# A change to a kernel

A Trainium2 kernel in Tile for eight cores. Each change is traced through the code before it is run; then its result is given, and at the end why.

## The inputs

From the reference program:

~~~python
D_MODEL = 2048
BATCH = 1
SEQ = 256
DEPTH = 2
HEAD_DIM = 128
N_HEADS = D_MODEL // HEAD_DIM
BRANCH_WIDTH = N_HEADS * HEAD_DIM
DSWA_PATTERNS = ((128, 1), (512, 4), (2048, 16))
N_GROUPS = 3
DSWA_QBLOCK = 128
MOBA_BLOCK = 256
MOBA_TOPK = 3
MOBA_QCHUNK = 16
N_MIXERS = 2
N_A = (DEPTH + 1) // 2
N_B = DEPTH // 2
A_IN_WIDTH = (3 * N_GROUPS + 1) * BRANCH_WIDTH
B_IN_WIDTH = 4 * BRANCH_WIDTH
EPS = 1e-6
NEG = -1e30
kernel_name = "hybrid_dilated_moba_adaln_trunk"
_drawn_inputs = setup_float32
def setup_float32(seed: int = 0) -> dict:
    key = jax.random.key(0)
    ks = jax.random.split(key, 10)
    f32 = jnp.float32
    x = jax.random.normal(ks[0], (BATCH, SEQ, D_MODEL), f32)
    c = jax.random.normal(ks[1], (BATCH, D_MODEL), f32)
    norm_w = 1.0 + 0.02 * jax.random.normal(ks[2], (DEPTH, D_MODEL), f32)
    mod_w = jax.random.normal(ks[3], (DEPTH, D_MODEL, 3 * D_MODEL), f32) * (0.5 * D_MODEL ** -0.5)
    mod_b = 0.02 * jax.random.normal(ks[4], (DEPTH, 3 * D_MODEL), f32)
    a_w_in = jax.random.normal(ks[5], (N_A, D_MODEL, A_IN_WIDTH), f32) * D_MODEL ** -0.5
    a_w_out = jax.random.normal(ks[6], (N_A, BRANCH_WIDTH, D_MODEL), f32) * BRANCH_WIDTH ** -0.5
    b_w_in = jax.random.normal(ks[7], (N_B, D_MODEL, B_IN_WIDTH), f32) * D_MODEL ** -0.5
    b_w_out = jax.random.normal(ks[8], (N_B, BRANCH_WIDTH, D_MODEL), f32) * BRANCH_WIDTH ** -0.5
    final_norm_w = 1.0 + 0.02 * jax.random.normal(ks[9], (D_MODEL,), f32)
    return {"x": x, "c": c, "norm_w": norm_w, "mod_w": mod_w, "mod_b": mod_b,
            "a_w_in": a_w_in, "a_w_out": a_w_out, "b_w_in": b_w_in, "b_w_out": b_w_out,
            "final_norm_w": final_norm_w}
def setup_float32(seed=0):
    import zlib
    import numpy as np
    out = dict(_drawn_inputs(seed))
    spreads = {}
    factors = {'norm_w': 8.0, 'mod_b': 4.903, 'final_norm_w': 2.791}
    for name, (base, spread) in spreads.items():
        noise = np.random.default_rng([zlib.crc32(name.encode()), seed]).standard_normal(out[name].shape)
        drawn = base * np.exp(spread * noise) if base else spread * noise
        out[name] = __import__('jax').numpy.asarray(drawn.astype(out[name].dtype))
    for name, factor in factors.items():
        out[name] = (out[name] * factor).astype(out[name].dtype)
    return out
def setup_inputs():
    return {k: jnp.asarray(v).astype(jnp.bfloat16) for k, v in setup_float32(0).items()}
~~~

## The kernel

This version passes the check below.

~~~python
import numpy as np
import concourse.bass as bass
from concourse import mybir
BF = mybir.dt.bfloat16
F32 = mybir.dt.float32
F16 = mybir.dt.float16
FR = mybir.dt.float32r
ET = mybir.EngineType
WINDOW = 5
ALU = mybir.AluOpType
ACTF = mybir.ActivationFunctionType
AX = mybir.AxisListType
P = 128
S = 256
D = 2048
KT = D // P
SCALE = 128 ** -0.5
EPS = 1e-6
ALL = ("core_a", "core_b", "hbm")
def input_shard_spec():
    return {
        "a_w_out": (None, None, ALL),
        "b_w_out": (None, None, ALL),
        "final_norm_w": (ALL,),
    }
def _tables():
    q = np.arange(P)[:, None]
    k = np.arange(P)[None, :]
    big = np.float32(-1e32)
    def tab(dist, ok):
        return np.where(ok, -dist.astype(np.float32), big).astype(np.float32)
    d0 = q - k
    d1 = q + P - k
    cols = []
    for dil in (1, 4, 16):
        cols.append(tab(d0, (d0 >= 0) & (d0 % dil == 0)))
    for dil, win in ((1, 128), (4, 512), (16, 2048)):
        cols.append(tab(d1, (d1 <= win) & (d1 % dil == 0)))
        cols.append(tab(d0, (d0 >= 0) & (d0 % dil == 0)))
    cols.append(tab(d0, d0 >= 0))
    cols.append(tab(d1, d1 >= 0))
    cols.append(tab(d0, d0 >= 0))
    table = np.concatenate(cols, axis=1).astype(np.float32)
    slopes = np.exp2(-8.0 * np.arange(1, 17, dtype=np.float32) / 16).astype(np.float32)
    import ml_dtypes
    return table.astype(ml_dtypes.bfloat16), np.tile(slopes[None, :] / SCALE, (P, 1)).astype(np.float32)
def kernel(tc, ins, outs):
    nc = tc.nc
    out = outs[0]
    G = [list(range(8))]
    x_d, c_d, nw_d, mw_d, mb_d = ins["x"], ins["c"], ins["norm_w"], ins["mod_w"], ins["mod_b"]
    awi, awo, bwi, bwo, fw_d = ins["a_w_in"], ins["a_w_out"], ins["b_w_in"], ins["b_w_out"], ins["final_norm_w"]
    table_np, slopes_np = _tables()
    tab_d = nc.inline_tensor(table_np, "bias_table")
    slp_d = nc.inline_tensor(slopes_np, "slope_table")
    idn_d = nc.inline_tensor(np.eye(P, dtype=np.float32), "ident_table")
    pid = nc.partition_id()
    mine = bass.ds(pid * 256, 256)
    with (
        tc.sbuf_pool(name="cst", bufs=1) as cst,
        tc.sbuf_pool(name="wts", bufs=1) as wts,
        tc.sbuf_pool(name="act", bufs=1) as act,
        tc.sbuf_pool(name="rcv", bufs=1) as rcv,
        tc.sbuf_pool(name="wrk", bufs=2) as wrk,
        tc.psum_pool(name="ps", bufs=1) as ps,
    ):
        def acc(shape, dt=F32, name="acc"):
            return ps.tile(shape, dt, tag="acc", bufs=3, name=name)
        def misc(shape, dt=F32, name="misc"):
            return ps.tile(shape, dt, tag="misc", bufs=2, name=name)
        m1r = [rcv.tile([P, 8, 2, n], F32, name=f"m1r{n}") for n in (4, 12)]
        s1r = rcv.tile([P, 8, 2], F32, name="s1r")
        oa = [rcv.tile([P, 8, S], F16, name=f"oa{h}") for h in range(2)]
        xa = [rcv.tile([P, 8, S + 2], F16, name=f"xa{h}") for h in range(2)]
        ssr = rcv.tile([P, 8, 2], F32, name="ssr")
        bufs = [*m1r, s1r, *oa, *xa, ssr]
        with tc.collective(replica_groups=G, shared_outs=[b[:] for b in bufs], sems=12) as cc, tc.manual_schedule(engines={ET.PE, ET.Pool, ET.SP}):
            sems = list(cc.sems)
            def gather(dst, src, pat="R p f -> S p R f"):
                sem = sems.pop(0)
                inc = cc.remote_dma_broadcast_einops(dst, src, remote_sem=sem, repeat=pat)
                cc.wait_inc(sem, inc, acquire=[dst])
            loads = []
            def ld(dst, src):
                ins = nc.sync.dma_start(out=dst, in_=src)
                if len(loads) >= WINDOW:
                    tc.add_manual_dep(ins.ins, loads[-WINDOW].ins.name, mybir.DependencyInfo(mybir.DependencyClass.Sync, mybir.DependencyReason.DATA), reason="load window")
                loads.append(ins)
            c2 = cst.tile([KT, P], BF, name="c2")
            nc.scalar.dma_start(out=c2[:], in_=c_d[:, :].rearrange("o (t p) -> (o t) p", p=P))
            idf = cst.tile([P, P], F32, name="idf")
            nc.scalar.dma_start(out=idf[:], in_=idn_d[:, :])
            prm = cst.tile([P, P], BF, name="prm")
            xt = [act.tile([P, D], BF, tag="T4", bufs=4, name=f"x{t}") for t in range(2)]
            for t in range(2):
                ld(xt[t][:], x_d[0, t * P:(t + 1) * P, :])
            xnT = [act.tile([P, 8, S], BF, tag="T4", bufs=4, name=f"xnT{i}") for i in range(2)]
            mw0 = mw_d[0].rearrange("(t p) n -> p t n", p=P)[:, bass.ds(pid * 2, 2)]
            mod0 = [wts.tile([P, 2, 2, n], BF, tag=f"M{i}", name=f"mod0{i}") for i, n in enumerate((512, 1536))]
            def load_mod0(i, t, a):
                lo, n = ((0, 512), (512, 1536))[i]
                ld(mod0[i][:, t, a], mw0[:, t, a * D + lo:a * D + lo + n])
            awv = awi[0].rearrange("(kt p) (a n) -> p kt a n", p=P, a=10)
            wqk = {}
            def load_wqk(k):
                if k % 2 == 0:
                    wqk[k // 2] = wts.tile([P, 2, 6, 256], BF, tag="W", bufs=6, name="wqk")
                for qk in range(2):
                    ld(wqk[k // 2][:, k % 2, qk::2], awv[:, k, qk:9:3, mine])
            for t in range(2):
                for a in range(2):
                    load_mod0(0, t, a)
            ld(prm[0:96, :], mb_d[:, :].rearrange("l (t p) -> (l t) p", p=P))
            ld(prm[96:128, :], nw_d[:, :].rearrange("l (t p) -> (l t) p", p=P))
            for k in range(2):
                load_wqk(k)
            for t in range(2):
                for a in range(2):
                    load_mod0(1, t, a)
            for k in range(2, KT):
                load_wqk(k)
            early = tc.manual_schedule(engines={ET.Activation, ET.DVE})
            early.__enter__()
            onf = cst.tile([P, P], F32, name="onf")
            nc.vector.memset(onf[:], 1.0)
            mhalf = cst.tile([P, 2], F32, name="mhalf")
            nc.gpsimd.memset(mhalf[:], -0.5)
            onb = cst.tile([P, 1], BF, name="onb")
            nc.vector.memset(onb[:], 1.0)
            ss = cst.tile([P, 2, 2], F32, name="ss")
            nc.vector.memset(ss[:], 0.0)
            idb = cst.tile([P, P], BF, name="idb")
            nc.vector.tensor_copy(idb[:], idf[:])
            idh = cst.tile([P, P], F16, name="idh")
            nc.vector.tensor_copy(idh[:], idf[:])
            cth = wrk.tile([KT, P], F32, tag="f", bufs=5, name="cth")
            nc.scalar.activation(out=cth[:], in_=c2[:], func=ACTF.Tanh, scale=0.5)
            chf = wrk.tile([KT, P], F32, tag="f", bufs=5, name="chf")
            nc.vector.tensor_scalar(out=chf[:], in0=c2[:], scalar1=0.5, scalar2=None, op0=ALU.mult)
            cs = wrk.tile([KT, P], F32, tag="f", bufs=5, name="cs")
            nc.vector.scalar_tensor_tensor(out=cs[:], in0=cth[:], scalar=1.0, in1=chf[:], op0=ALU.add, op1=ALU.mult)
            cps = misc([P, KT], F32, "cps")
            nc.tensor.transpose(cps[:], cs[:], idf[0:KT, 0:KT])
            cond = cst.tile([P, KT, 2], F16, name="cond")
            nc.vector.tensor_copy(cond[:, :, 0], cps[:])
            nc.vector.tensor_tensor(out=cond[:, :, 1], in0=cps[:], in1=cond[:, :, 0], op=ALU.subtract)
            condo = cst.tile([P, 2, 2], F16, name="condo")
            nc.vector.tensor_copy(condo[:], cond[:, bass.ds(pid * 2, 2)])
            hT = act.tile([P, KT, S], F16, name="hT")
            junk = hT[:].rearrange("p k s -> p (k s)")
            tps = [acc([P, 8, S], BF, f"tp{i}") for i in range(2)]
            nc.scalar.activation(out=junk[:, 0:1024], in_=xt[0][:, 0:1024], func=ACTF.Square, accum_out=ss[:, 0, 0:1])
            for t in range(2):
                for k in range(KT):
                    nc.tensor.transpose(tps[k // 8][:, k % 8, t * P:(t + 1) * P], xt[t][:, k * P:(k + 1) * P], idb[:])
            prt = cst.tile([P, P], F32, name="prt")
            nc.scalar.activation(out=junk[:, 2048:3072], in_=xt[1][:, 0:1024], func=ACTF.Square, accum_out=ss[:, 1, 0:1])
            for t in range(2):
                nc.vector.tensor_tensor_reduce(out=junk[:, 2048 * t + 1024:2048 * t + 2048], in0=xt[t][:, 1024:2048], in1=xt[t][:, 1024:2048], scale=1.0, scalar=0.0, op0=ALU.mult, op1=ALU.add, accum_out=ss[:, t, 1:2])
            g0 = cst.tile([P, KT], F32, name="g0")
            s0c = cst.tile([P, KT], F32, name="s0c")
            def mod0_send(i):
                n = (4, 12)[i]
                mp = misc([P, 2, n, 2], F32, f"mp{i}")
                for a in range(2):
                    for j in range(n):
                        for t in range(2):
                            nc.tensor.matmul(mp[:, a, j], lhsT=mod0[i][:, t, a, j * P:(j + 1) * P], rhs=condo[:, t], start=t == 0, stop=t == 1)
                m1s = cst.tile([P, 2, n], F32, name=f"m1s{i}")
                nc.vector.tensor_reduce(out=m1s[:], in_=mp[:], axis=AX.X, op=ALU.add)
                gather(m1r[i][:].rearrange("p r a n -> p r (a n)"), m1s[:].rearrange("p a n -> p (a n)"))
            def mod0_recv(i):
                lo, n = ((0, 4), (4, 12))[i]
                mv = cst.tile([P, 2, n], F32, name=f"m1v{i}")
                nc.vector.tensor_reduce(out=mv[:], in_=m1r[i][:].rearrange("p r a n -> p a n r"), axis=AX.X, op=ALU.add)
                pv = prt[:, 0:32].rearrange("p (a n) -> p a n", a=2)[:, :, lo:lo + n]
                nc.vector.tensor_tensor(out=mv[:], in0=mv[:], in1=pv, op=ALU.add)
                nc.vector.scalar_tensor_tensor(out=g0[:, lo:lo + n], in0=mv[:, 1], scalar=1.0, in1=prt[:, 96 + lo:96 + lo + n], op0=ALU.add, op1=ALU.mult)
                nc.vector.tensor_copy(s0c[:, lo:lo + n], mv[:, 0])
            def xT_copy(q):
                nc.vector.tensor_copy(xnT[q // 2][:, q % 2 * 4:q % 2 * 4 + 4], tps[q // 2][:, q % 2 * 4:q % 2 * 4 + 4])
            r1 = cst.tile([P, 2], F32, name="r1")
            nc.vector.tensor_reduce(out=r1[:], in_=ss[:], axis=AX.X, op=ALU.add)
            nc.vector.tensor_scalar(out=r1[:], in0=r1[:], scalar1=1.0 / D, scalar2=EPS, op0=ALU.mult, op1=ALU.add)
            nc.gpsimd.tensor_tensor(out=r1[:], in0=r1[:], in1=mhalf[:], op=ALU.pow)
            mod0_send(0)
            xT_copy(0)
            def spread(r, name):
                rb = misc([P, S], F32, f"ps_{name}")
                for t in range(2):
                    nc.tensor.matmul(rb[:, t * P:(t + 1) * P], lhsT=r[:, t:t + 1].to_broadcast([P, P]), rhs=idf[:], start=True, stop=True)
                w = cst.tile([P, S], F32, name=name)
                nc.scalar.copy(out=w[:], in_=rb[:])
                return w
            r1b = spread(r1, "r1b")
            pps = misc([P, P], BF, "pps")
            nc.tensor.transpose(pps[:], prm[:], idb[:])
            nc.scalar.copy(out=prt[:], in_=pps[:])
            for q in range(1, 4):
                xT_copy(q)
            slp = cst.tile([P, 2], F32, name="slp")
            ld(slp[:], slp_d[:, bass.ds(pid * 2, 2)])
            tab = act.tile([P, 1536], BF, tag="T4", bufs=4, name="tab")
            ld(tab[:], tab_d[:, :])
            zw = []
            for i in range(2):
                w = act.tile([P, 8, 256], BF, tag="T4", bufs=4, name=f"zw{i}")
                zw.append(w)
                ld(w[:], awv[:, 8 * i:8 * i + 8, 9, mine])
            wv = []
            for k in range(KT):
                w = wts.tile([P, 3, 256], BF, tag="V", bufs=16, name="wv")
                wv.append(w)
                ld(w[:], awv[:, k, 2:9:3, mine])
            def convert(k):
                res = []
                for j in range(2):
                    w = wts.tile([P, 3, 256], FR, tag="wr", bufs=5, name="wr")
                    s = wqk[k // 2][:, k % 2, 3 * j:3 * j + 3]
                    if j == 0:
                        nc.vector.tensor_copy(w[:], s)
                    else:
                        nc.scalar.copy(out=w[:, 0], in_=s[:, 0])
                        nc.gpsimd.tensor_copy(w[:, 1:3], s[:, 1:3])
                    res.append(w)
                return res
            qkp = [acc([P, 2, 2, S], F32, f"qkp{g}") for g in range(3)]
            bias = [cst.tile([P, 1536], F32, name=f"bias{h}") for h in range(2)]
            wrs = {0: convert(0)}
            mod0_recv(0)
            for k in range(KT):
                h32 = wrk.tile([P, S], F32, tag="f", bufs=5, name="h32")
                nc.vector.scalar_tensor_tensor(out=h32[:], in0=xnT[k // 8][:, k % 8], scalar=g0[:, k:k + 1], in1=r1b[:], op0=ALU.mult, op1=ALU.mult)
                hr = wrk.tile([P, S], FR, tag="hr", bufs=3, name="hr")
                nc.scalar.activation(out=hr[:], in_=h32[:], func=ACTF.Identity, bias=s0c[:, k:k + 1])
                nc.scalar.activation(out=hT[:, k], in_=h32[:], func=ACTF.Identity, bias=s0c[:, k:k + 1])
                if k + 1 < KT and k + 1 not in wrs:
                    wrs[k + 1] = convert(k + 1)
                wr = wrs.pop(k)
                for b in range(6):
                    g, qk = b // 2, b % 2
                    for h in range(2):
                        nc.tensor.matmul(qkp[g][:, qk, h], lhsT=wr[b // 3][:, b % 3, h * P:(h + 1) * P], rhs=hr[:], start=k == 0 and h == 0, stop=k == KT - 1 and h == 1)
                if k == 1:
                    mod0_send(1)
                if k == 3:
                    mod0_recv(1)
                if k in (11, 13):
                    h = (k - 11) // 2
                    nc.scalar.activation(out=bias[h][:], in_=tab[:], func=ACTF.Copy, scale=slp[:, h:h + 1])
            early.__exit__(None, None, None)
            mvec = [mw_d[l].rearrange("(kt p) n -> p kt n", p=P)[:, :, bass.ds(pid * 256 + off, 256)] for l, off in ((0, 4096), (1, 0), (1, 2048), (1, 4096))]
            mr = {}
            def load_mr(i):
                w = wts.tile([P, 12, 256], BF, tag="W", bufs=6, name="mr")
                mr[i] = w
                u = 12 * i
                while u < min(12 * i + 12, 64):
                    n = min(16 - u % 16, 12 * i + 12 - u)
                    ld(w[:, u - 12 * i:u - 12 * i + n], mvec[u // 16][:, u % 16:u % 16 + n])
                    u += n
            for i in range(4):
                load_mr(i)
            xs = act.tile([P, 2, 256], BF, name="xs")
            ld(xs[:], x_d[0].rearrange("(t p) n -> p t n", p=P)[:, :, mine])
            fwb = cst.tile([P, 256], BF, name="fwb")
            ld(fwb[:], fw_d[:].unsqueeze(0).to_broadcast([P, 256]))
            woa = wts.tile([P, KT, 256], BF, tag="M1", name="woa")
            for i in range(2):
                ld(woa[:, 8 * i:8 * i + 8], awo[0].rearrange("(kt p) n -> p kt n", p=P)[:, 8 * i:8 * i + 8])
            bwv = bwi[0].rearrange("(kt p) (a n) -> p kt a n", p=P, a=4)
            wb = {}
            for k in [2 * r + ct for ct in range(2) for r in range(8)]:
                wb[k] = wts.tile([P, 4, 256], BF, tag="V", bufs=16, name="wb")
                ld(wb[k][:], bwv[:, k, :, mine])
            wob = []
            for i in range(2):
                w = wts.tile([P, 8, 256], BF, tag="W", bufs=6, name="wob")
                wob.append(w)
                ld(w[:], bwo[0].rearrange("(kt p) n -> p kt n", p=P)[:, 8 * i:8 * i + 8])
            for i in range(4, 6):
                load_mr(i)
            zp = misc([P, 2, S], F32, "zpA")
            def z_proj(ks):
                for k in ks:
                    for h in range(2):
                        nc.tensor.matmul(zp[:, h], lhsT=zw[k // 8][:, k % 8, h * P:(h + 1) * P], rhs=hT[:, k], start=k == 0 and h == 0, stop=k == KT - 1 and h == 1)
            z_proj(range(KT))
            qkT, qkL = [], []
            for g in range(3):
                w = act.tile([P, 2, 2, S], F16, tag="qkT", bufs=3, name=f"qkT{g}")
                wl = act.tile([P, 2, 2, S], F16, tag="qkL", bufs=3, name=f"qkL{g}")
                for a in range(2):
                    nc.scalar.copy(out=w[:, a], in_=qkp[g][:, a])
                    nc.vector.tensor_tensor(out=wl[:, a], in0=qkp[g][:, a], in1=w[:, a], op=ALU.subtract)
                qkT.append(w)
                qkL.append(wl)
            def softmax(sp, bias_ap, n, name):
                sb = act.tile([P, n], F32, tag="T4", bufs=4, name=f"sb_{name}")
                mx = wrk.tile([P, 1], F32, tag="mx", name=f"mx_{name}")
                nc.vector.tensor_tensor_reduce(out=sb[:], in0=sp, in1=bias_ap, scale=1.0, scalar=-3.0e38, op0=ALU.add, op1=ALU.max, accum_out=mx[:])
                nm = wrk.tile([P, 1], F32, tag="nm", name=f"nm_{name}")
                nc.vector.tensor_scalar(out=nm[:], in0=mx[:], scalar1=-SCALE, scalar2=None, op0=ALU.mult)
                sm = wrk.tile([P, 1], F32, tag="sm", name=f"sm_{name}")
                pe = wrk.tile([P, n], F16, tag=f"pe{n}", name=f"pe_{name}")
                nc.scalar.activation(out=pe[:], in_=sb[:], func=ACTF.Exp, bias=nm[:], scale=SCALE, accum_out=sm[:])
                rs = wrk.tile([P, 1], F32, tag="rs", name=f"rs_{name}")
                nc.vector.reciprocal(rs[:], sm[:])
                nc.vector.tensor_scalar(out=pe[:], in0=pe[:], scalar1=rs[:], scalar2=None, op0=ALU.mult)
                return pe
            def attention_probs(q, k, ng, boff, h, name):
                def scores(dst, g, qs, ks):
                    pairs = [(a, b) for a in range(len(q(g))) for b in range(len(k(g))) if a + b < 2]
                    for i, (a, b) in enumerate(pairs):
                        nc.tensor.matmul(dst, lhsT=q(g)[a][:, qs], rhs=k(g)[b][:, ks], start=i == 0, stop=i == len(pairs) - 1)
                s0 = misc([P, ng * P], F32, f"s0{name}")
                for g in range(ng):
                    scores(s0[:, g * P:(g + 1) * P], g, slice(0, P), slice(0, P))
                p0 = softmax(s0[:], bias[h][:, boff:boff + ng * P], ng * P, f"a{name}")
                s1 = acc([P, ng * S], F32, f"s1{name}")
                for g in range(ng):
                    scores(s1[:, g * S:(g + 1) * S], g, slice(P, S), slice(0, S))
                p1 = softmax(s1[:], bias[h][:, boff + ng * P:boff + 3 * ng * P], ng * S, f"b{name}")
                return p0, p1
            def transpose_probs(p0, p1, ng, name):
                tp = acc([P, ng, 3, P], F16, f"tp{name}")
                for g in range(ng):
                    nc.tensor.transpose(tp[:, g, 0], p0[:, g * P:(g + 1) * P], idh[:])
                    nc.tensor.transpose(tp[:, g, 1], p1[:, g * S:g * S + P], idh[:])
                    nc.tensor.transpose(tp[:, g, 2], p1[:, g * S + P:(g + 1) * S], idh[:])
                w = wrk.tile([P, ng, 3, P], F16, tag=f"pT{ng}", name=f"pT{name}")
                nc.scalar.copy(out=w[:], in_=tp[:])
                return w
            def attention_out(pT, v, ng, name):
                op = misc([P, S], F32, f"op{name}")
                for g in range(ng):
                    nc.tensor.matmul(op[:], lhsT=v(g, 0), rhs=pT[:, g, 0:2].rearrange("p a b -> p (a b)"), start=g == 0, stop=False)
                for g in range(ng):
                    nc.tensor.matmul(op[:, P:S], lhsT=v(g, 1), rhs=pT[:, g, 2], start=False, stop=g == ng - 1)
                return op
            th = act.tile([P, 2, S], F32, tag="qkL", bufs=3, name="thA")
            nc.scalar.activation(out=th[:], in_=zp[:], func=ACTF.Tanh, scale=0.5)
            sz = wrk.tile([P, 2, S], F32, tag="z2", bufs=1, name="szA")
            nc.vector.scalar_tensor_tensor(out=sz[:], in0=th[:], scalar=1.0, in1=zp[:], op0=ALU.add, op1=ALU.mult)
            vps = []
            def v_proj(ks):
                for k in ks:
                    if k == 0:
                        vps.extend(acc([P, 768], F32, f"vp{t}") for t in range(2))
                    for t in range(2):
                        lhs = hT[:, k, t * P:(t + 1) * P]
                        nc.tensor.matmul(vps[t][:, 0:512], lhsT=lhs, rhs=wv[k][:, 0:2], start=k == 0, stop=k == KT - 1)
                        nc.tensor.matmul(vps[t][:, 512:768], lhsT=lhs, rhs=wv[k][:, 2], start=k == 0, stop=k == KT - 1)
            def probs_a(h):
                return attention_probs(lambda g: (qkT[g][:, 0, h], qkL[g][:, 0, h]), lambda g: (qkT[g][:, 1, h], qkL[g][:, 1, h]), 3, 0, h, f"A{h}")
            pa, pTa = [probs_a(0)], []
            v_proj(range(0, 4))
            pa.append(probs_a(1))
            v_proj(range(4, 10))
            pTa.append(transpose_probs(*pa[0], 3, "A0"))
            v_proj(range(10, 13))
            pTa.append(transpose_probs(*pa[1], 3, "A1"))
            v_proj(range(13, 16))
            va = [act.tile([P, 3, 256], F16, name=f"va{t}") for t in range(2)]
            nc.scalar.copy(out=va[0][:], in_=vps[0][:].rearrange("p (g n) -> p g n", g=3))
            nc.vector.tensor_copy(va[1][:], vps[1][:].rearrange("p (g n) -> p g n", g=3))
            for h in range(2):
                op = attention_out(pTa[h], lambda g, t, h=h: va[t][:, g, h * P:(h + 1) * P], 3, f"A{h}")
                go = wrk.tile([P, S], F16, tag="b", bufs=4, name=f"goA{h}")
                nc.vector.scalar_tensor_tensor(out=go[:], in0=op[:], scalar=0.5, in1=sz[:, h], op0=ALU.mult, op1=ALU.mult)
                gather(oa[h][:], go[:])
            own = cst.tile([P, 4, 2], F32, name="own")
            def own_mod(lo, hi):
                mp2 = misc([P, hi - lo, 2, 2], F32, f"mp2{lo}")
                for v in range(lo, hi):
                    for ct in range(2):
                        for k in range(KT):
                            u = 16 * v + k
                            nc.tensor.matmul(mp2[:, v - lo, ct], lhsT=mr[u // 12][:, u % 12, ct * P:(ct + 1) * P], rhs=cond[:, k], start=k == 0, stop=k == KT - 1)
                nc.vector.tensor_reduce(out=own[:, lo:hi], in_=mp2[:], axis=AX.X, op=ALU.add)
                for v in range(lo, hi):
                    nc.vector.tensor_tensor(out=own[:, v], in0=own[:, v], in1=prt[:, bass.ds(pid * 2 + 32 + 16 * v, 2)], op=ALU.add)
            own_mod(0, 3)
            gather(s1r[:], own[:, 1])
            g1 = cst.tile([P, 2], F32, name="g1")
            nc.vector.scalar_tensor_tensor(out=g1[:], in0=own[:, 2], scalar=1.0, in1=prt[:, bass.ds(pid * 2 + 112, 2)], op0=ALU.add, op1=ALU.mult)
            xsp = misc([P, 2, S], BF, "xsp")
            for ct in range(2):
                for t in range(2):
                    nc.tensor.transpose(xsp[:, ct, t * P:(t + 1) * P], xs[:, t, ct * P:(ct + 1) * P], idb[:])
            xsT = act.tile([P, 2, S], BF, name="xsT")
            nc.vector.tensor_copy(xsT[:], xsp[:])
            x1T, sq = [], []
            for ct in range(2):
                yp = misc([P, S], F32, f"ypA{ct}")
                for h in range(2):
                    for r in range(8):
                        nc.tensor.matmul(yp[:], lhsT=woa[:, 2 * r + h, ct * P:(ct + 1) * P], rhs=oa[h][:, r], start=h == 0 and r == 0, stop=h == 1 and r == 7)
                w = act.tile([P, S], F32, name=f"x1T{ct}")
                nc.vector.scalar_tensor_tensor(out=w[:], in0=yp[:], scalar=own[:, 0, ct:ct + 1], in1=xsT[:, ct], op0=ALU.mult, op1=ALU.add)
                x1T.append(w)
                xg = wrk.tile([P, S], F16, tag="b", bufs=4, name=f"xg{ct}")
                nc.vector.scalar_tensor_tensor(out=xg[:], in0=w[:], scalar=g1[:, ct:ct + 1], in1=r1b[:], op0=ALU.mult, op1=ALU.mult)
                gather(xa[ct][:, :, 0:S], xg[:])
                w2 = wrk.tile([P, S], BF, tag="b", bufs=4, name=f"sq{ct}")
                nc.scalar.activation(out=w2[:], in_=w[:], func=ACTF.Square)
                sq.append(w2)
            ssp = misc([P, 2], F32, "ssp")
            for t in range(2):
                for ct in range(2):
                    nc.tensor.matmul(ssp[:, t:t + 1], lhsT=sq[ct][:, t * P:(t + 1) * P], rhs=onb[:], start=ct == 0, stop=ct == 1)
            sss = cst.tile([P, 2], F32, name="sss")
            nc.vector.tensor_copy(sss[:], ssp[:])
            gather(ssr[:], sss[:])
            s1b = cst.tile([P, KT], F16, name="s1b")
            nc.vector.tensor_copy(s1b[:], s1r[:].rearrange("p r c -> p (r c)"))
            bp = misc([P, 3, 2], F32, "bp")
            for ai, a in enumerate((0, 2, 3)):
                for h in range(2):
                    for k in range(KT):
                        nc.tensor.matmul(bp[:, ai, h:h + 1], lhsT=wb[k][:, a, h * P:(h + 1) * P], rhs=s1b[:, k:k + 1], start=k == 0, stop=k == KT - 1)
            bsh = cst.tile([P, 3, 2], F32, name="bsh")
            nc.vector.tensor_copy(bsh[:], bp[:])
            bzh = cst.tile([P, 2], F32, name="bzh")
            nc.vector.tensor_scalar(out=bzh[:], in0=bsh[:, 2], scalar1=0.5, scalar2=None, op0=ALU.mult)
            qkb = acc([P, 2, 2, S], F32, "qkb")
            for ct in range(2):
                for r in range(8):
                    for qk in range(2):
                        for h in range(2):
                            nc.tensor.matmul(qkb[:, qk, h], lhsT=wb[2 * r + ct][:, qk, h * P:(h + 1) * P], rhs=xa[ct][:, r, 0:S], start=ct == 0 and r == 0 and h == 0, stop=ct == 1 and r == 7 and h == 1)
            r2 = cst.tile([P, 2], F32, name="r2")
            nc.vector.tensor_reduce(out=r2[:], in_=ssr[:].rearrange("p r j -> p j r"), axis=AX.X, op=ALU.add)
            nc.vector.tensor_scalar(out=r2[:], in0=r2[:], scalar1=1.0 / D, scalar2=EPS, op0=ALU.mult, op1=ALU.add)
            nc.gpsimd.tensor_tensor(out=r2[:], in0=r2[:], in1=mhalf[:, 0:2], op=ALU.pow)
            ir1 = cst.tile([P, 2], F32, name="ir1")
            nc.vector.reciprocal(ir1[:], r1[:])
            nc.vector.tensor_tensor(out=r2[:], in0=r2[:], in1=ir1[:], op=ALU.mult)
            r2b = spread(r2, "r2b")
            qkT1 = act.tile([P, 2, 2, S], F16, tag="qkL", bufs=3, name="qkT1")
            for h in range(2):
                w = wrk.tile([P, S], F32, tag="f", bufs=5, name=f"qr{h}")
                nc.vector.tensor_tensor(out=w[:], in0=qkb[:, 0, h], in1=r2b[:], op=ALU.mult)
                nc.scalar.activation(out=qkT1[:, 0, h], in_=w[:], func=ACTF.Identity, bias=bsh[:, 0, h:h + 1])
                nc.vector.tensor_tensor(out=qkT1[:, 1, h], in0=qkb[:, 1, h], in1=r2b[:], op=ALU.mult)
            vb = []
            def vb_proj(t):
                vp = acc([P, 256], F32, f"vbp{t}")
                for ct in range(2):
                    for r in range(8):
                        nc.tensor.matmul(vp[:], lhsT=xa[ct][:, r, t * P:(t + 1) * P], rhs=wb[2 * r + ct][:, 2], start=ct == 0 and r == 0, stop=ct == 1 and r == 7)
                w = act.tile([P, 256], F16, tag="qkL", bufs=3, name=f"vb{t}")
                nc.scalar.activation(out=w[:], in_=vp[:], func=ACTF.Copy, scale=r2[:, t:t + 1])
                vb.append(w)
            def zb_proj(h):
                zq = acc([P, S], F32, f"zpB{h}")
                for ct in range(2):
                    for r in range(8):
                        nc.tensor.matmul(zq[:], lhsT=wb[2 * r + ct][:, 3, h * P:(h + 1) * P], rhs=xa[ct][:, r, 0:S], start=ct == 0 and r == 0, stop=ct == 1 and r == 7)
                zr = wrk.tile([P, S], F32, tag="f", bufs=5, name=f"zrB{h}")
                nc.vector.tensor_tensor(out=zr[:], in0=zq[:], in1=r2b[:], op=ALU.mult)
                t1 = wrk.tile([P, S], F32, tag="f", bufs=5, name=f"thB{h}")
                nc.scalar.activation(out=t1[:], in_=zr[:], func=ACTF.Tanh, scale=0.5, bias=bzh[:, h:h + 1])
                zz = wrk.tile([P, S], F32, tag="f", bufs=5, name=f"zzB{h}")
                nc.vector.tensor_scalar(out=zz[:], in0=zr[:], scalar1=bsh[:, 2, h:h + 1], scalar2=0.5, op0=ALU.add, op1=ALU.mult)
                w = act.tile([P, S], F32, name=f"szB{h}")
                nc.vector.scalar_tensor_tensor(out=w[:], in0=t1[:], scalar=1.0, in1=zz[:], op0=ALU.add, op1=ALU.mult)
                return w
            def finish_head(h):
                pT = transpose_probs(*pb[h], 1, f"B{h}")
                op = attention_out(pT, lambda g, t, h=h: vb[t][:, h * P:(h + 1) * P], 1, f"B{h}")
                go = wrk.tile([P, S], F16, tag="b", bufs=4, name=f"goB{h}")
                nc.vector.scalar_tensor_tensor(out=go[:], in0=op[:], scalar=bsh[:, 1, h:h + 1], in1=szb[h][:], op0=ALU.add, op1=ALU.mult)
                gather(oa[h][:], go[:])
            vb_proj(0)
            pb = [attention_probs(lambda g, h=h: (qkT1[:, 0, h],), lambda g, h=h: (qkT1[:, 1, h],), 1, 1152, h, f"B{h}") for h in range(2)]
            vb_proj(1)
            szb = [zb_proj(0)]
            finish_head(0)
            szb.append(zb_proj(1))
            finish_head(1)
            own_mod(3, 4)
            x1p = misc([P, 2, 256], F32, "x1p")
            for t in range(2):
                for ct in range(2):
                    nc.tensor.transpose(x1p[:, t, ct * P:(ct + 1) * P], x1T[ct][:, t * P:(t + 1) * P], idf[:])
            x1k = act.tile([P, 2, 256], F32, tag="qkT", bufs=3, name="x1k")
            nc.scalar.copy(out=x1k[:], in_=x1p[:])
            gp = misc([P, 256], F32, "gp")
            for ct in range(2):
                dg = wrk.tile([P, P], F32, tag="dg", name=f"dgg{ct}")
                nc.vector.tensor_scalar(out=dg[:], in0=idf[:], scalar1=own[:, 3, ct:ct + 1], scalar2=None, op0=ALU.mult)
                nc.tensor.matmul(gp[:, ct * P:(ct + 1) * P], lhsT=onf[:], rhs=dg[:], start=True, stop=True)
            gb = act.tile([P, 256], F32, name="gb")
            nc.scalar.copy(out=gb[:], in_=gp[:])
            yt = [misc([P, 256], F32, f"ypB{t}") for t in range(2)]
            for h in range(2):
                for t in range(2):
                    for r in range(8):
                        nc.tensor.matmul(yt[t][:], lhsT=oa[h][:, r, t * P:(t + 1) * P], rhs=wob[r // 4][:, 2 * (r % 4) + h], start=h == 0 and r == 0, stop=h == 1 and r == 7)
            fr = [xa[t][:].bitcast(BF) for t in range(2)]
            for t in range(2):
                w = wrk.tile([P, 256], F32, tag="f", bufs=5, name=f"yg{t}")
                nc.vector.tensor_tensor(out=w[:], in0=yt[t][:], in1=gb[:], op=ALU.mult)
                x2 = wrk.tile([P, 256], F32, tag="f", bufs=5, name=f"x2{t}")
                nc.vector.tensor_tensor(out=x2[:], in0=w[:], in1=x1k[:, t], op=ALU.add)
                junk = wrk.tile([P, 256], BF, tag="b", bufs=4, name=f"jk{t}")
                xw = act.tile([P, 258], BF, name=f"xw{t}")
                nc.scalar.activation(out=junk[:], in_=x2[:], func=ACTF.Square, accum_out=xw[:, 256:258].bitcast(F32))
                nc.vector.tensor_tensor(out=xw[:, 0:256], in0=x2[:], in1=fwb[:], op=ALU.mult)
                gather(fr[t].bitcast(mybir.dt.uint16), xw[:].bitcast(mybir.dt.uint16))
            for t in range(2):
                r3 = wrk.tile([P, 1], F32, tag="r3", name=f"r3{t}")
                nc.vector.tensor_reduce(out=r3[:], in_=fr[t][:, :, 256:258].bitcast(F32).rearrange("p r j -> p (r j)"), axis=AX.X, op=ALU.add)
                nc.vector.tensor_scalar(out=r3[:], in0=r3[:], scalar1=1.0 / D, scalar2=EPS, op0=ALU.mult, op1=ALU.add)
                nc.gpsimd.tensor_tensor(out=r3[:], in0=r3[:], in1=mhalf[:, 0:1], op=ALU.pow)
                fo = act.tile([P, 8, 256], BF, tag="T4", bufs=4, name=f"fo{t}")
                nc.vector.tensor_scalar(out=fo[:], in0=fr[t][:, :, 0:256], scalar1=r3[:], scalar2=None, op0=ALU.mult)
                nc.sync.dma_start(out=out[0, t * P:(t + 1) * P, :], in_=fo[:].rearrange("p r n -> p (r n)"))
~~~

## The check

Each version is built for the chip and then run in the instruction-level simulator with its race detector on. The run must end, and the outputs must be finite and agree with the reference within bounds. A version can fail by a data race, a semaphore race, a deadlock, NaN or inf, wrong values, a read of memory that it has not written, or a refusal by the build. The simulator fills memory that was never written with NaN and refuses most reads of bytes that still belong to an earlier tile. Tile gives a tile its slot at its first write; tiles of one tag take their slots in the order in which the code first writes them, while other ready work may be reordered; a deadlock over slots is found when the kernel is built. The race detector takes semaphore waits and drains, with what follows from them, as order. Queue order serves between TensorE's matmuls and transposes, except in the row-tile case below; on another engine it does not order a compute instruction's write after an earlier compute instruction's read, whatever the distance. It also counts as data races, when nothing orders them, two engines on one PSUM bank and 32-partition quadrant, reads included; two matmuls from different row tiles of one tiling mode into one bank and quadrant; and two Pool instructions in which different Q7 cores both read or both write the same 16 partitions, the cores being counted from each operand's start partition. A wait on an engine's compute instruction covers its earlier compute instructions. Most reads of SBUF or PSUM bytes last written under another tensor's name are refused, padding included.

## Change 1, to the kernel above

~~~diff
--- before.py
+++ after.py
@@ -6,7 +6,7 @@
 F16 = mybir.dt.float16
 FR = mybir.dt.float32r
 ET = mybir.EngineType
-WINDOW = 5
+IN_FLIGHT = 1050 * 1024
 ALU = mybir.AluOpType
 ACTF = mybir.ActivationFunctionType
 AX = mybir.AxisListType
@@ -68,57 +68,59 @@
             return ps.tile(shape, dt, tag="acc", bufs=3, name=name)
         def misc(shape, dt=F32, name="misc"):
             return ps.tile(shape, dt, tag="misc", bufs=2, name=name)
-        m1r = [rcv.tile([P, 8, 2, n], F32, name=f"m1r{n}") for n in (4, 12)]
+        m1r = [rcv.tile([P, 8, 2, n], F32, name=f"m1r{i}") for i, n in enumerate((4, 4, 8))]
         s1r = rcv.tile([P, 8, 2], F32, name="s1r")
         oa = [rcv.tile([P, 8, S], F16, name=f"oa{h}") for h in range(2)]
         xa = [rcv.tile([P, 8, S + 2], F16, name=f"xa{h}") for h in range(2)]
         ssr = rcv.tile([P, 8, 2], F32, name="ssr")
         bufs = [*m1r, s1r, *oa, *xa, ssr]
-        with tc.collective(replica_groups=G, shared_outs=[b[:] for b in bufs], sems=12) as cc, tc.manual_schedule(engines={ET.PE, ET.Pool, ET.SP}):
+        with tc.collective(replica_groups=G, shared_outs=[b[:] for b in bufs], sems=13) as cc, tc.manual_schedule(engines={ET.PE, ET.Pool, ET.SP}):
             sems = list(cc.sems)
             def gather(dst, src, pat="R p f -> S p R f"):
                 sem = sems.pop(0)
                 inc = cc.remote_dma_broadcast_einops(dst, src, remote_sem=sem, repeat=pat)
                 cc.wait_inc(sem, inc, acquire=[dst])
             loads = []
-            def ld(dst, src):
+            def order(ins, on, why):
+                tc.add_manual_dep(ins.ins, on.ins.name, mybir.DependencyInfo(mybir.DependencyClass.Sync, mybir.DependencyReason.DATA), reason=why)
+            def ld(dst, src, after=None):
                 ins = nc.sync.dma_start(out=dst, in_=src)
-                if len(loads) >= WINDOW:
-                    tc.add_manual_dep(ins.ins, loads[-WINDOW].ins.name, mybir.DependencyInfo(mybir.DependencyClass.Sync, mybir.DependencyReason.DATA), reason="load window")
-                loads.append(ins)
+                loads.append((ins, 2 * int(np.prod(dst.shape))))
+                total = 0
+                for prev, size in reversed(loads):
+                    total += size
+                    if total > IN_FLIGHT and prev is not ins:
+                        order(ins, prev, "load window")
+                        break
+                if after is not None:
+                    order(ins, after, "send first")
+            idf = cst.tile([P, P], F32, name="idf")
+            nc.scalar.dma_start(out=idf[:], in_=idn_d[:, :])
             c2 = cst.tile([KT, P], BF, name="c2")
             nc.scalar.dma_start(out=c2[:], in_=c_d[:, :].rearrange("o (t p) -> (o t) p", p=P))
-            idf = cst.tile([P, P], F32, name="idf")
-            nc.scalar.dma_start(out=idf[:], in_=idn_d[:, :])
             prm = cst.tile([P, P], BF, name="prm")
             xt = [act.tile([P, D], BF, tag="T4", bufs=4, name=f"x{t}") for t in range(2)]
             for t in range(2):
-                ld(xt[t][:], x_d[0, t * P:(t + 1) * P, :])
+                for a in range(2):
+                    ld(xt[t][:, a * 1024:a * 1024 + 1024], x_d[0, t * P:(t + 1) * P, a * 1024:a * 1024 + 1024])
             xnT = [act.tile([P, 8, S], BF, tag="T4", bufs=4, name=f"xnT{i}") for i in range(2)]
             mw0 = mw_d[0].rearrange("(t p) n -> p t n", p=P)[:, bass.ds(pid * 2, 2)]
-            mod0 = [wts.tile([P, 2, 2, n], BF, tag=f"M{i}", name=f"mod0{i}") for i, n in enumerate((512, 1536))]
-            def load_mod0(i, t, a):
-                lo, n = ((0, 512), (512, 1536))[i]
-                ld(mod0[i][:, t, a], mw0[:, t, a * D + lo:a * D + lo + n])
+            COLS = ((0, 512), (512, 512), (1024, 1024))
+            mod0 = [wts.tile([P, 2, 2, n], BF, tag=f"M{i}", name=f"mod0{i}") for i, (lo, n) in enumerate(COLS)]
+            def load_mod0(i, after=None):
+                lo, n = COLS[i]
+                for t in range(2):
+                    for a in range(2):
+                        ld(mod0[i][:, t, a], mw0[:, t, a * D + lo:a * D + lo + n], after)
             awv = awi[0].rearrange("(kt p) (a n) -> p kt a n", p=P, a=10)
             wqk = {}
-            def load_wqk(k):
+            def load_wqk(k, after=None):
                 if k % 2 == 0:
                     wqk[k // 2] = wts.tile([P, 2, 6, 256], BF, tag="W", bufs=6, name="wqk")
                 for qk in range(2):
-                    ld(wqk[k // 2][:, k % 2, qk::2], awv[:, k, qk:9:3, mine])
-            for t in range(2):
-                for a in range(2):
-                    load_mod0(0, t, a)
-            ld(prm[0:96, :], mb_d[:, :].rearrange("l (t p) -> (l t) p", p=P))
-            ld(prm[96:128, :], nw_d[:, :].rearrange("l (t p) -> (l t) p", p=P))
-            for k in range(2):
-                load_wqk(k)
-            for t in range(2):
-                for a in range(2):
-                    load_mod0(1, t, a)
-            for k in range(2, KT):
-                load_wqk(k)
+                    ld(wqk[k // 2][:, k % 2, qk::2], awv[:, k, qk:9:3, mine], after if qk == 0 else None)
+            load_mod0(0)
+            load_wqk(0)
             early = tc.manual_schedule(engines={ET.Activation, ET.DVE})
             early.__enter__()
             onf = cst.tile([P, P], F32, name="onf")
@@ -133,6 +135,13 @@
             nc.vector.tensor_copy(idb[:], idf[:])
             idh = cst.tile([P, P], F16, name="idh")
             nc.vector.tensor_copy(idh[:], idf[:])
+            warm = cst.tile([P, 512], BF, name="warm")
+            nc.vector.memset(warm[:], 0.0)
+            def keep_warm(n):
+                wp = misc([P, 512], F32, "warm")
+                for i in range(n):
+                    nc.tensor.matmul(wp[:], lhsT=warm[:, 0:P], rhs=warm[:], start=True, stop=True)
+            keep_warm(6)
             cth = wrk.tile([KT, P], F32, tag="f", bufs=5, name="cth")
             nc.scalar.activation(out=cth[:], in_=c2[:], func=ACTF.Tanh, scale=0.5)
             chf = wrk.tile([KT, P], F32, tag="f", bufs=5, name="chf")
@@ -159,18 +168,20 @@
                 nc.vector.tensor_tensor_reduce(out=junk[:, 2048 * t + 1024:2048 * t + 2048], in0=xt[t][:, 1024:2048], in1=xt[t][:, 1024:2048], scale=1.0, scalar=0.0, op0=ALU.mult, op1=ALU.add, accum_out=ss[:, t, 1:2])
             g0 = cst.tile([P, KT], F32, name="g0")
             s0c = cst.tile([P, KT], F32, name="s0c")
+            sent = []
             def mod0_send(i):
-                n = (4, 12)[i]
+                n = (4, 4, 8)[i]
                 mp = misc([P, 2, n, 2], F32, f"mp{i}")
                 for a in range(2):
                     for j in range(n):
                         for t in range(2):
                             nc.tensor.matmul(mp[:, a, j], lhsT=mod0[i][:, t, a, j * P:(j + 1) * P], rhs=condo[:, t], start=t == 0, stop=t == 1)
                 m1s = cst.tile([P, 2, n], F32, name=f"m1s{i}")
-                nc.vector.tensor_reduce(out=m1s[:], in_=mp[:], axis=AX.X, op=ALU.add)
+                red = nc.vector.tensor_reduce(out=m1s[:], in_=mp[:], axis=AX.X, op=ALU.add)
+                sent.append(red)
                 gather(m1r[i][:].rearrange("p r a n -> p r (a n)"), m1s[:].rearrange("p a n -> p (a n)"))
             def mod0_recv(i):
-                lo, n = ((0, 4), (4, 12))[i]
+                lo, n = ((0, 4), (4, 4), (8, 8))[i]
                 mv = cst.tile([P, 2, n], F32, name=f"m1v{i}")
                 nc.vector.tensor_reduce(out=mv[:], in_=m1r[i][:].rearrange("p r a n -> p a n r"), axis=AX.X, op=ALU.add)
                 pv = prt[:, 0:32].rearrange("p (a n) -> p a n", a=2)[:, :, lo:lo + n]
@@ -184,6 +195,16 @@
             nc.vector.tensor_scalar(out=r1[:], in0=r1[:], scalar1=1.0 / D, scalar2=EPS, op0=ALU.mult, op1=ALU.add)
             nc.gpsimd.tensor_tensor(out=r1[:], in0=r1[:], in1=mhalf[:], op=ALU.pow)
             mod0_send(0)
+            load_wqk(1, sent[0])
+            load_wqk(2)
+            load_mod0(1)
+            ld(prm[0:96, :], mb_d[:, :].rearrange("l (t p) -> (l t) p", p=P))
+            ld(prm[96:128, :], nw_d[:, :].rearrange("l (t p) -> (l t) p", p=P))
+            for k in range(3, 6):
+                load_wqk(k)
+            load_mod0(2)
+            for k in range(6, KT):
+                load_wqk(k)
             xT_copy(0)
             def spread(r, name):
                 rb = misc([P, S], F32, f"ps_{name}")
@@ -206,7 +227,8 @@
             for i in range(2):
                 w = act.tile([P, 8, 256], BF, tag="T4", bufs=4, name=f"zw{i}")
                 zw.append(w)
-                ld(w[:], awv[:, 8 * i:8 * i + 8, 9, mine])
+                for j in range(2):
+                    ld(w[:, 4 * j:4 * j + 4], awv[:, 8 * i + 4 * j:8 * i + 4 * j + 4, 9, mine])
             wv = []
             for k in range(KT):
                 w = wts.tile([P, 3, 256], BF, tag="V", bufs=16, name="wv")
@@ -245,6 +267,10 @@
                     mod0_send(1)
                 if k == 3:
                     mod0_recv(1)
+                if k == 5:
+                    mod0_send(2)
+                if k == 7:
+                    mod0_recv(2)
                 if k in (11, 13):
                     h = (k - 11) // 2
                     nc.scalar.activation(out=bias[h][:], in_=tab[:], func=ACTF.Copy, scale=slp[:, h:h + 1])
@@ -256,7 +282,7 @@
                 mr[i] = w
                 u = 12 * i
                 while u < min(12 * i + 12, 64):
-                    n = min(16 - u % 16, 12 * i + 12 - u)
+                    n = min(16 - u % 16, 12 * i + 12 - u, 4)
                     ld(w[:, u - 12 * i:u - 12 * i + n], mvec[u // 16][:, u % 16:u % 16 + n])
                     u += n
             for i in range(4):
@@ -265,9 +291,9 @@
             ld(xs[:], x_d[0].rearrange("(t p) n -> p t n", p=P)[:, :, mine])
             fwb = cst.tile([P, 256], BF, name="fwb")
             ld(fwb[:], fw_d[:].unsqueeze(0).to_broadcast([P, 256]))
-            woa = wts.tile([P, KT, 256], BF, tag="M1", name="woa")
-            for i in range(2):
-                ld(woa[:, 8 * i:8 * i + 8], awo[0].rearrange("(kt p) n -> p kt n", p=P)[:, 8 * i:8 * i + 8])
+            woa = wts.tile([P, KT, 256], BF, tag="M2", name="woa")
+            for i in range(4):
+                ld(woa[:, 4 * i:4 * i + 4], awo[0].rearrange("(kt p) n -> p kt n", p=P)[:, 4 * i:4 * i + 4])
             bwv = bwi[0].rearrange("(kt p) (a n) -> p kt a n", p=P, a=4)
             wb = {}
             for k in [2 * r + ct for ct in range(2) for r in range(8)]:
@@ -277,7 +303,8 @@
             for i in range(2):
                 w = wts.tile([P, 8, 256], BF, tag="W", bufs=6, name="wob")
                 wob.append(w)
-                ld(w[:], bwo[0].rearrange("(kt p) n -> p kt n", p=P)[:, 8 * i:8 * i + 8])
+                for j in range(2):
+                    ld(w[:, 4 * j:4 * j + 4], bwo[0].rearrange("(kt p) n -> p kt n", p=P)[:, 8 * i + 4 * j:8 * i + 4 * j + 4])
             for i in range(4, 6):
                 load_mr(i)
             zp = misc([P, 2, S], F32, "zpA")
~~~

### Trace

1. The diff in order.
 - `WINDOW` becomes `IN_FLIGHT`, a byte budget.
 - `m1r` becomes three receive tiles (n = 4, 4, 8) and `sems` goes from 12 to 13.
 - `ld` picks its window predecessor by bytes and takes an optional `after`.
 - The `idf` and `c2` DMAs swap, and each `xt` load splits into halves.
 - `mod0` becomes tags M0, M1 and M2.
 - A `warm` SBUF tile and `keep_warm(6)` add matmuls into a `misc` slot.
 - `mod0_send`/`mod0_recv` handle three pieces, and `red` is kept in `sent`.
 - Most `wqk` loads, the later `mod0` loads and the `prm` loads move behind `mod0_send(0)`.
 - `zw`, `mr`, `woa` and `wob` load in smaller parts, and `woa` moves to tag M2.
 - The k loop gains `mod0_send(2)` at 5 and `mod0_recv(2)` at 7.

2. Semaphores. `gather` pops one per call. The calls are mod0 3, oa 2 for layer A, s1r 1, xa 2, ssr 1, oa 2 for layer B and fr 2. That is 13, equal to `sems=13`. Each new gather has its own destination among the `m1r` tiles, all listed in `bufs`.

3. SBUF growth: does 1024 B of `warm` fit? Bytes per partition, small tiles padded to 32 B:
 - act: T4 16384, hT 8192, xs 1024, qkT 6144, qkL 6144, va 3072, xsT 1024, x1T 2048, szB 2048, gb 1024, xw 1088. Sum 48192.
 - wts: M0 4096, M1 4096, M2 max(8192, 8192), W 6×6144 = 36864, V 16×2048 = 32768, wr 5×3072 = 15360. Sum 101376. The M tags were 4096 + 12288, so that total is unchanged.
 - rcv: m1r 256+256+512 = 1024 (before, 256+768), s1r 64, oa 8192, xa 8256, ssr 64. Sum 17600.
 - wrk: f 5120, hr 3072, four scalar tags 256, pe tags 6144, pT tags 6144, z2 2048, b 2048, dg 1024, r3 64. Sum 25920.
 - cst: 18304 before, of which bias is 12288 and r1b and r2b 2048; with `warm`, 19328.
 
 The total is 212416. The Trainium skill gives about 208 KiB usable on trn2 after the DMA scratch. It fits with about 400 B left. The margin is narrow but positive.

4. PSUM. `misc` holds at most [P,512] F32, one bank, and `wp` is exactly that. `acc` takes 3×2 banks and `misc` 2×1, eight in all, as before.

5. `keep_warm`. `nc.vector.memset(warm[:], 0.0)` writes the tile in full before the matmul reads it. Operands are [P,128] and [P,512] BF, with a 512-column F32 output, which is legal. All six matmuls use `start=True`, stay on TensorE, and nothing reads `wp`. The `misc` first-write order is warm, cps, mp0: mp0 takes warm's slot, written by the same engine after it. Two writers on one queue with full 128-row tiles raise no bank conflict.

6. The byte window. The loop finds the newest earlier load at which the running sum passes 1075200, and `ins` waits on it. For `wqk` k=3, qk=0: 196608, +8192, +24576, +4×131072 = 753664, +196608 = 950272, +196608 = 1146880, so it waits on the first `wqk` k=2 load. For the first loads, 4×262144 = 1048576 stays under; the first mod0 load, 131072 more, waits on the first `xt` half. Every edge points to an earlier load on SP, so these edges alone form no cycle. The `slp` size is undercounted as 2-byte, which changes only the budget. Data readiness does not rest on the window: each consumer still depends on its own load.

7. Can `load_wqk(1, sent[0])` block SP for ever? It waits for `red`, the reduction of mp0. mp0 needs mod0[0], condo (from c2 and idf) and the earlier PE transposes of `xt`. SP issued `xt` and `load_mod0(0)` before; the scalar queue issued c2 and idf. DVE work ahead of `red` is the constants, `chf` and `cs` (which needs the Activation Tanh `cth`), the cond copies and subtraction, the squares, and the r1 reduction and scaling, which need the Activation squares of `xt`. None needs `prm` or wqk 1. The wait ends.

8. The late `prm`. Its loads are written before `nc.tensor.transpose(pps[:], prm[:], idb[:])` in the code and follow only wqk 1, wqk 2 and mod0(1) on SP. `prt` is first read in `mod0_recv(0)`, after the copy from pps. So it is written before its first read.

9. Slots of W (6). wqk 0 to 7 are eight tiles; k=12 opens the seventh and waits for wqk[0], read by `convert(0)` and `convert(1)`. `convert(1)` is issued in trip k=0, after `mod0_recv(0)`, which needs only prm and the first gather. `load_mod0(2)` comes after wqk 5, ahead of that block, so `mod0_send(2)` is fed. k=14 waits for wqk[1], freed by `convert(3)` in trip 2.

10. T4 (4). Order stays x0, x1, xnT0, xnT1, tab, zw0, zw1. zw1 waits for xnT0, last read at k=7. That trip needs g0[4:8] from `mod0_recv(1)` at k=3, fed by mod0[1], loaded much earlier. `mod0_recv(2)` comes after the read of k=7 and its `mod0[2]` is also ahead of zw on SP. No cycle appears.

11. Values in the three pieces. `COLS` gives 0:512, 512:1024, 1024:2048, which are 4, 4 and 8 column groups; recv uses lo 0, 4, 8. Trip 0 reads g0[0]; trip 3 reads g0[3], then recv(1) writes 4:8; trip 4 reads g0[4]. Trip 7 reads g0[7], then recv(2) writes 8:16; trip 8 reads g0[8]; trip 15 reads g0[15]. `prt[:, 96+lo:96+lo+n]` ends at 112. Are the two matmuls per column of mp safe in one bank? Each t pair finishes before the next `start`. The Trainium skill says `first_mm` clears bits, not data, so finished columns keep their sums.

12. Does `mod0_send(2)` stall a queue? At k=5 PE has run its trip, DVE reduces mp2, and Pool has already issued `convert(6)`. Every core sends at k=5 before it receives at k=7, so the cross-core wait is met.

13. `woa` on M2 is first written after mod0[2] is released by the k=5 matmuls, and its four parts cover 16 rows. `mr` parts: u = 0, 4, 8, then 12, 16, 20, up to 60; each stays inside one 16-row vector, and all 64 rows are covered. `zw` and `wob` halves cover 8 rows each.

14. Forecast. No step reached a failure. The tightest point is space, about 400 B under the limit. The riskiest new access is the SP wait on `red`, closed by `load_mod0(0)` and the `xt` loads standing ahead of it on SP. A pass is expected.

Verdict before the run: it passes the check (chance of passing: 85 in 100).

### Result

The version passed the check.

## Why change 1 passed

A near version deadlocked:

~~~text
concourse.bass_interp.DeadlockException: Deadlock detected!
Tile m1r4_120 (needed by I-129, InstRemoteDMABroadcastHostgenTriggerAnt from kernel.py::77) is waiting for a slot of tag 'm1r4' (without tag= or offset=, a tile's tag is its name) of pool 'rcv' (bufs=1); all of that tag's slots are held by m1r4_119.
Tile wqk_296 (needed by I-297, InstDMACopy from kernel.py::87) is waiting for a slot of tag 'W' of pool 'wts' (bufs=6); all of that tag's slots are held by wqk_153, wqk_261, wqk_272, wqk_281, wqk_286, wqk_291.
If the tiles on a line above must be live at the same time, raise bufs= for their tag or give some of them another tag.
[cut]
~~~

From that version to this one:

~~~diff
--- before.py
+++ after.py
@@ -69,5 +69,5 @@
         def misc(shape, dt=F32, name="misc"):
             return ps.tile(shape, dt, tag="misc", bufs=2, name=name)
-        m1r = [rcv.tile([P, 8, 2, n], F32, name=f"m1r{n}") for n in (4, 4, 8)]
+        m1r = [rcv.tile([P, 8, 2, n], F32, name=f"m1r{i}") for i, n in enumerate((4, 4, 8))]
         s1r = rcv.tile([P, 8, 2], F32, name="s1r")
         oa = [rcv.tile([P, 8, S], F16, name=f"oa{h}") for h in range(2)]
~~~

The place where the near version broke is the receive tiles. The change turns two into three and two of them have the same width, n = 4. The message gives the rule: "without tag= or offset=, a tile's tag is its name", and pool `rcv` has `bufs=1`. The passing line `name=f"m1r{i}") for i, n in enumerate((4, 4, 8))` gives m1r0, m1r1 and m1r2: three tags, a slot each.

The near version wrote `name=f"m1r{n}"`, so both n = 4 tiles carried tag `m1r4` with one slot. Its message says m1r4_120, needed by I-129, waits while m1r4_119 holds that slot. Counting from the hunk header, kernel.py::77 is the `tc.collective(... shared_outs=[b[:] for b in bufs] ...)` line. The tiles are therefore needed together at the collective's entry, while the first tile's reader, `mod0_recv(0)`, comes far later. The wqk_296 line likely follows from this: six W slots are held because the first to come free, that of wqk[0], is last read by `convert(1)`, which the code writes after `mod0_recv(0)`, a reader of a stalled gather.

The kernel before the change used the same `{n}` naming safely, since 4 and 12 differ. A deadlock over slots is found when the kernel is built, so the run in the simulator never began.

On a chip. No chip run of this version is shown, and a pass in the simulator leaves that open.

The trace in hindsight. The pass was forecast for largely sound reasons, but the point that the near version broke was assumed. Step 2 says each gather "has its own destination among the `m1r` tiles", and step 3 counts 256+256+512; neither quotes `name=f"m1r{i}"`, which makes them separate slots. Step 8 is false in "follow only wqk 1, wqk 2 and mod0(1) on SP": the xt halves, `load_mod0(0)` and `load_wqk(0)` also precede the prm loads; no effect. Recounted and right: 13 gathers, the total of 212416 B, 1146880 against 1075200 for the window, and wqk k = 12 opening the seventh W tile. The pass settles the doubts over space, W and T4 slots and the SP wait on `red`.

To carry over. When a change adds a tile to a list whose names come from a shape, check that the names stay distinct: in Tile the tag of a tile without `tag=` or `offset=` is its name, and two SBUF or PSUM tiles of one pool needed together under one tag with `bufs=1` deadlock at build.
